# A change to a kernel

A Trainium2 kernel in Tile for eight cores. Each change is traced through the code before it is run; then its result is given, and at the end why.

## The inputs

From the reference program:

~~~python
D_MODEL = 1024
BATCH = 1
SEQ = 2048
DEPTH = 1
N_Q_HEADS = 8
N_KV_HEADS = 2
HEAD_DIM = 64
ATTN_WIDTH = N_Q_HEADS * HEAD_DIM
KV_WIDTH = N_KV_HEADS * HEAD_DIM
WINDOW = 128
BLOCK = 128
ROPE_DIM = HEAD_DIM // 4
ROPE_THETA = 500000.0
SSM_WIDTH = D_MODEL // 2
SSM_GROUP = 16
N_SSM_GROUPS = SSM_WIDTH // SSM_GROUP
SSM_STATE = 64
N_DIRS = 2
DT_MIN = 1e-3
DT_MAX = 1e-1
MIX_WIDTH = ATTN_WIDTH + SSM_WIDTH
IN_WIDTH = ATTN_WIDTH + 2 * KV_WIDTH + SSM_WIDTH
D_FF = 2816
CONV_WIDTH = 3
EPS = 1e-6
kernel_name = "hymba_s5_swa_convffn_encoder"
F32 = jnp.float32
_first_inputs = setup_float32
_narrow_inputs = setup_float32
~~~

The reference program's inputs, by name, type and shape, before any split over the cores:

~~~text
x: bfloat16 [1, 2048, 1024]
norm_mix_g: bfloat16 [1, 1024]
w_in: bfloat16 [1, 1024, 1280]
a_re: bfloat16 [1, 2, 32, 64]
a_im: bfloat16 [1, 2, 32, 64]
log_step: bfloat16 [1, 2, 32]
b_re: bfloat16 [1, 2, 32, 64, 16]
b_im: bfloat16 [1, 2, 32, 64, 16]
c_re: bfloat16 [1, 2, 32, 16, 64]
c_im: bfloat16 [1, 2, 32, 16, 64]
d_skip: bfloat16 [1, 32, 16]
w_glu: bfloat16 [1, 512, 512]
sink: bfloat16 [1, 8]
norm_attn_g: bfloat16 [1, 512]
norm_ssm_g: bfloat16 [1, 512]
w_out: bfloat16 [1, 1024, 1024]
norm_ffn_g: bfloat16 [1, 1024]
w_up: bfloat16 [1, 1024, 5632]
conv_w: bfloat16 [1, 3, 5632]
conv_b: bfloat16 [1, 5632]
w_down: bfloat16 [1, 2816, 1024]
norm_final_g: bfloat16 [1024]
~~~

## The kernel

This version passes the check below. Parts that the changes do not touch are left out, as marked.

~~~python
import math
import numpy as np
import ml_dtypes
from concourse import mybir, bass
from concourse.libnrt import PhysicalAddress, get_dma_mask_from_physical, logical_to_physical_core_id
from concourse.kernels.custom_comms.mesh import tile_mesh_alltoall_device, tile_mesh_allgather_device
A = mybir.AluOpType
AF = mybir.ActivationFunctionType
AX = mybir.AxisListType
BF = mybir.dt.bfloat16
F32 = mybir.dt.float32
I32 = mybir.dt.int32
G8 = [list(range(8))]
AXES = ("core_a", "core_b", "hbm")
NEG = -1.0e30
EPS = 1e-6
def input_shard_spec():
    return {
        "a_re": (None, None, AXES, None), "a_im": (None, None, AXES, None),
        "log_step": (None, None, AXES),
        "b_re": (None, None, AXES, None, None), "b_im": (None, None, AXES, None, None),
        "c_re": (None, None, AXES, None, None), "c_im": (None, None, AXES, None, None),
        "d_skip": (None, AXES, None),
    }
def host_consts():
    bf = ml_dtypes.bfloat16
    c = {}
    K = np.zeros((128, 8, 17), np.float32)
# ... lines 29 to 37 left out
    jv = np.stack([np.arange(256), 255 - np.arange(256)]).astype(np.float32)
    c["jv"] = np.broadcast_to(jv.reshape(1, 512), (128, 512)).astype(bf)
    r = np.array([8 * (i % 16) + 2 * (i // 16 % 4) + i // 64 for i in range(128)])
    ident = np.eye(128, dtype=np.float32)
# ... lines 42 to 52 left out
    em = np.zeros((8, 128, 4, 128), np.float32)
    sel = np.zeros((8, 8, 2), np.float32)
    for R in range(8):
# ... lines 56 to 59 left out
        for base in (0, 64):
# ... lines 61 to 64 left out
        for i, (mm, edge) in enumerate(((mA, 0), (mB, 7), (mB, 0), (mA, 7))):
# ... lines 66 to 84 left out
def kernel(tc, ins, outs):
    nc = tc.nc
    out = outs[0]
    C = {k: nc.inline_tensor(v, name="hc_" + k) for k, v in host_consts().items()}
    x = ins["x"]
    def after(inst, earlier):
        tc.add_manual_dep(inst.ins, earlier.ins.name,
                          mybir.DependencyInfo(mybir.DependencyClass.Sync, mybir.DependencyReason.DATA), reason="order")
    def alltoall(dst, src):
        with tc.collective(replica_groups=G8, shared_outs=[dst], sems=1) as cc:
            inc = cc.remote_dma_broadcast_einops(dst, src, remote_sem=cc.sems[0], rearrange="R p S f -> S p R f")
            cc.wait_inc(cc.sems[0], inc, acquire=[dst])
            return cc.last_trigger
    def rstd(pool, ss, n, scale, name):
        v = pool.tile([128, n], F32, name=name + "v", tag=name + "v")
        nc.vector.tensor_scalar(v[:], ss, scale, EPS, A.mult, A.add)
        sh = pool.tile([128, n], I32, name=name + "s", tag=name + "s")
        nc.vector.tensor_scalar(sh[:], v[:].bitcast(I32), 1, None, A.logical_shift_right)
        y = pool.tile([128, n], I32, name=name + "y", tag=name + "y")
        nc.vector.tensor_scalar(y[:], sh[:], -1.0, float(0x5f3759df), A.mult, A.add)
        yf = y[:].bitcast(F32)
        t = pool.tile([128, n], F32, name=name + "t", tag=name + "t")
        for _ in range(2):
            nc.vector.tensor_tensor(t[:], yf, yf, A.mult)
            nc.vector.tensor_tensor(t[:], t[:], v[:], A.mult)
            nc.vector.tensor_scalar(t[:], t[:], -0.5, 1.5, A.mult, A.add)
            nc.vector.tensor_tensor(yf, yf, t[:], A.mult)
        return yf
    import contextlib
    with contextlib.ExitStack() as st:
        W = st.enter_context(tc.tile_pool(name="W", bufs=1))
        pid = nc.sync.partition_id()
        def wt(name, shape, dt=BF):
            return W.tile(shape, dt, name=name, tag=name)
        xB = [wt("xB%d" % t, [128, 1024]) for t in range(2)]
        PH = contextlib.ExitStack()
        PA = PH.enter_context(tc.tile_pool(name="PA", bufs=1))
        PS = PH.enter_context(tc.tile_pool(name="PSC", bufs=2))
        def pt(name, shape, dt=BF, tag=None):
            return PA.tile(shape, dt, name=name, tag=tag or name)
        xH = [pt("xH%d" % t, [128, 1024]) for t in range(2)]
        c1 = wt("c1", [128, 396])
        ident = c1[:, 0:128]
# ... lines 128 to 135 left out
        for i, nm in enumerate(("a_re", "a_im")):
# ... lines 137 to 151 left out
        for i, nm in enumerate(("b_re", "b_im")):
            for h in range(2):
                nc.sync.dma_start(out=bt[64 * h:64 * h + 64, i], in_=ins[nm][0].rearrange("d g p c -> p (d g) c"))
        for i, nm in enumerate(("c_re", "c_im")):
# ... lines 156 to 161 left out
        mkA = c2[:, 0:128]
        mkB = c2[:, 128:256]
        psw = c2[:, 256:384]
        jv = c2[:, 384:896].rearrange("p (a b) -> p a b", a=2)
# ... lines 166 to 174 left out
        em = pc[:, 1024:1536].rearrange("p (a f) -> p a f", a=4)
# ... lines 176 to 180 left out
        nc.sync.dma_start(out=prow[1][0:44, :], in_=ins["conv_b"][0].rearrange("(a p) -> a p", p=128))
        nc.sync.dma_start(out=prow[1][44:48, :], in_=cw[128:132])
        nc.sync.dma_start(out=prow[2][:], in_=cw[0:128])
        snk = pt("snk", [128, 8])
        nc.sync.dma_start(out=snk[:], in_=ins["sink"][0].unsqueeze(0).broadcast_to([128, 8]))
        w_glu = pt("w_glu", [128, 4, 512])
        w_out = pt("w_out", [128, 8, 1024])
        wup = ins["w_up"][0].rearrange("(k p) n -> p k n", p=128)
        NW = 3
        w_up = {c: [W.tile([128, 8, 256], BF, name="wu%d_%d" % (c, gv)) for gv in range(2)] for c in range(NW)}
        gfin = wt("gfin", [128, 1024])
        wd = ins["w_down"][0].rearrange("(k p) n -> p k n", p=128)
        def load_up(c):
            first = None
            for gv in range(2):
                for h in range(2):
                    i = nc.sync.dma_start(out=w_up[c][gv][:, 4 * h:4 * h + 4, :],
                                          in_=wup[:, 4 * h:4 * h + 4, 2816 * gv + 256 * c:2816 * gv + 256 * c + 256])
                    first = first or i
            return first
        PP = PH.enter_context(tc.psum_pool(name="PP", bufs=1))
        def ps(tag, shape=(128, 512), dt=F32, bufs=None):
            return PP.tile(list(shape), dt, name=tag, tag=tag, bufs=bufs) if bufs else PP.tile(list(shape), dt, name=tag, tag=tag)
        pcol = wt("pcol", [128, 200], F32)
        def cols(lst):
            for i, (o, n) in lst:
                tp = ps("tp", (128, 8, 128), BF, bufs=2)
                nc.tensor.transpose(tp[:, 0, 0:n], prow[i][:], ident[0:n, 0:n])
                nc.vector.tensor_copy(pcol[:, o:o + n], tp[:, 0, 0:n])
        cols(((0, (0, 24)),))
        g_mix = lambda k: pcol[:, k:k + 1]
        g_att = lambda k: pcol[:, 8 + k:9 + k]
        g_ssm = pcol[:, 12:16]
        g_ffn = lambda k: pcol[:, 16 + k:17 + k]
        def cwv(tap, a):
            n = 44 * tap + a
            n = 72 + n if n < 128 else 68 + n - 128
            return pcol[:, n:n + 1]
        cbv = lambda a: pcol[:, 24 + a:25 + a]
        hgs = wt("hgs", [128, 4], F32)
        nc.vector.tensor_scalar(hgs[:], g_ssm, 0.5, None, A.mult)
        tpa = ps("tp", (128, 8, 128), BF, bufs=2)
        nc.tensor.transpose(tpa[:, 0, 0:16], arow[:], ident[0:16, 0:16])
        aa = pt("aa", [128, 2, 8], F32)
        nc.vector.tensor_copy(aa[:], tpa[:, 0, 0:16].rearrange("p (a g) -> p a g", a=2))
        step = pt("step", [128, 8], F32)
        nc.scalar.activation(step[:], lst[:], AF.Exp)
        ar = pt("ar", [128, 8], F32)
        th = pt("th", [128, 8], F32)
        nc.vector.tensor_tensor(ar[:], aa[:, 0, :], step[:], A.mult)
        nc.vector.tensor_tensor(th[:], aa[:, 1, :], step[:], A.mult)
        nc.vector.tensor_scalar(th[:], th[:], 1.0 / (2 * math.pi), None, A.mult)
        mag = pt("mag", [128, 8, 17], F32)
# ... lines 234 to 239 left out
        MAGIC = 12582912.0
        def frac(buf, tmp):
            nc.vector.tensor_scalar(tmp, buf, MAGIC, MAGIC, A.add, A.subtract)
            nc.vector.tensor_tensor(buf, buf, tmp, A.subtract)
# ... lines 244 to 254 left out
        XY = pt("XY", [128, 2, 8, 17])
# ... lines 256 to 261 left out
        def norm1(tiles, dst, quick):
            ss = PS.tile([128, 2], F32, name="ss", tag="ss")
            for t in range(2):
                sq = PA.tile([128, 1024], BF, name="sqs", tag="sqs%d" % t)
                if t == 0:
                    nc.scalar.activation(sq[:], tiles[t][:], AF.Square, accum_out=ss[:, 0:1])
                else:
                    nc.vector.scalar_tensor_tensor(sq[:], tiles[t][:], 1.0, tiles[t][:], A.mult, A.mult, accum_out=ss[:, 1:2])
            if quick:
                r = PS.tile([128, 2], F32, name="n1r", tag="n1r")
                nc.scalar.activation(r[:], ss[:], AF.Sqrt, scale=1.0 / 1024, bias=epst[:])
                nc.vector.reciprocal(r[:], r[:])
            else:
                r = rstd(PS, ss[:], 2, 1.0 / 1024, "n1")
            for t in range(2):
                xn = PS.tile([128, 1024], BF, name="xn", tag="xn")
                nc.vector.tensor_scalar(xn[:], tiles[t][:], r[:, t:t + 1], None, A.mult)
                tp = ps("tp", (128, 8, 128), BF, bufs=2)
                for k in range(8):
                    nc.tensor.transpose(tp[:, k, :], xn[:, 128 * k:128 * k + 128], ident)
                nc.vector.tensor_tensor(dst[:, 0:5, 128 * t:128 * t + 128], tp[:, 0:5, :],
                                        pcol[:, 0:5].unsqueeze(2).to_broadcast([128, 5, 128]), A.mult)
                for k in range(5, 8):
                    nc.scalar.activation(dst[:, k, 128 * t:128 * t + 128], tp[:, k, :], AF.Copy, scale=g_mix(k))
        hp = tc.high_priority()
        hp.__enter__()
        norm1(xB, hTo, True)
        usend = pt("usend", [128, 8, 4, 2, 16])
        for t in range(2):
            pu = ps("mm", bufs=6)
# ... lines 292 to 317 left out
        pdk = ps("mm", bufs=6)
# ... lines 319 to 355 left out
        BP = pt("BP", [128, 8, 16, 16])
        KP = pt("KP", [128, 8, 16, 16])
# ... lines 358 to 363 left out
        wcv = lambda gd: KP[:, gd, (8 if gd < 4 else 0):(16 if gd < 4 else 8), :].rearrange("p a c -> p (a c)")
        def cmul(dst, g0, ng, lo, n, P, eng):
            tm = []
            for i in range(2):
                t = pt("cm", [128, 4, 16, 16], tag=("sqs%d" if eng is nc.vector else "cmg%d") % i)
                eng.tensor_tensor(t[:, 0:ng, 0:n], XY[:, i, g0:g0 + ng, lo:lo + n].unsqueeze(3).to_broadcast([128, ng, n, 16]),
                                  P[:, i, g0:g0 + ng].unsqueeze(2).to_broadcast([128, ng, n, 16]), A.mult)
                tm.append(t)
            eng.tensor_tensor(dst, tm[0][:, 0:ng, 0:n], tm[1][:, 0:ng, 0:n], A.subtract)
        for h in range(2):
            cmul(WBp[:, 4 * h:4 * h + 4, 0:128].rearrange("p g (s c) -> p g s c", c=16), 4 * h, 4, 0, 8, bbh, nc.vector)
        WB = pt("WB", [128, 8, 2, 128])
        tp = ps("tp", (128, 8, 128), BF, bufs=2)
        for gd in range(8):
            nc.tensor.transpose(tp[:, gd, :], WBp[:, gd, 0:128], ident)
        nc.scalar.activation(WB[:, :, 0, :], tp[:], AF.Copy)
        nc.scalar.activation(WB[:, :, 1, 0:64], tp[:, :, 64:128], AF.Copy)
        nc.scalar.activation(WB[:, :, 1, 64:128], tp[:, :, 0:64], AF.Copy, scale=-1.0)
        for h in range(2):
            o = 7 - 7 * h
            cmul(KP[:, 4 * h:4 * h + 4, o:o + 9], 4 * h, 4, 8, 9, cT, nc.gpsimd)
            o = 8 - 8 * h
            src = KP[:, 4 * h:4 * h + 4, o:o + 8].rearrange("p g a c -> p g (a c)")
            nc.vector.tensor_copy(WCp[0:64, 4 * h:4 * h + 4, :], src[64:128])
            nc.vector.tensor_scalar(WCp[64:128, 4 * h:4 * h + 4, :], src[0:64], -1.0, None, A.mult)
        T = pt("T", [128, 4, 128])
        dg = pt("dg", [128, 4, 128])
        for g in range(4):
            nc.vector.tensor_scalar(dg[:, g, :], ident, dsk[:, g:g + 1], None, A.mult)
        for g in range(4):
            tq = ps("mm", bufs=6)
            n = 0
            for d in range(2):
                gd = 4 * d + g
                for s in range(8):
                    lh = BP[:, gd, 7 - s:15 - s, :].rearrange("p a c -> p (a c)")
                    rh = KP[:, gd, 7 + d - s:15 + d - s, :].rearrange("p a c -> p (a c)")
                    nc.tensor.matmul(tq[:, 0:128], lh, rh, start=(n == 0), stop=(n == 15))
                    n += 1
            nc.vector.tensor_tensor(T[:, g, :], tq[:, 0:128], dg[:, g, :], A.add)
        th8 = pt("th8", [128, 8], F32)
        nc.vector.tensor_scalar(th8[:], th[:], 8.0, None, A.mult)
        t8t = pt("t8t", [128, 8], F32)
        frac(th8[:], t8t[:])
        rot = pt("rot", [128, 8, 2, 256])
        nmag = pt("nmag", [128, 1], F32)
        nc.vector.memset(nmag[:], -MAGIC)
        hpi = pt("hpi", [128, 1], F32)
        nc.vector.memset(hpi[:], math.pi / 2)
        for h in range(4):
            p8 = PS.tile([128, 2, 256], F32, name="p8", tag="p8")
            p8t = PS.tile([128, 2, 256], F32, name="p8t", tag="p8t")
            for e in range(2):
                nc.gpsimd.tensor_scalar(p8t[:, e], jv[:, h // 2], th8[:, 2 * h + e:2 * h + e + 1], MAGIC, A.mult, A.add)
            nc.scalar.activation(p8t[:], p8t[:], AF.Identity, bias=nmag[:])
            for e in range(2):
                nc.vector.scalar_tensor_tensor(p8[:, e], jv[:, h // 2], th8[:, 2 * h + e:2 * h + e + 1], p8t[:, e], A.mult, A.subtract)
            nc.scalar.activation(rot[:, 2 * h:2 * h + 2, 1, :], p8[:], AF.Sin, scale=2 * math.pi)
            nc.scalar.activation(p8t[:], p8[:], AF.Abs)
            nc.scalar.activation(rot[:, 2 * h:2 * h + 2, 0, :], p8t[:], AF.Sin, scale=-2 * math.pi, bias=hpi[:])
        U = pt("U", [128, 8, 4, 32])
        nc.vector.transpose(U[:].rearrange("p R g j -> p (R g j)"), urec[:].rearrange("p R n -> p (R n)"))
        SS = pt("SS", [128, 8, 2, 257], tag="w_u")
        nc.gpsimd.memset(SS[:, 0:4, :, 0:1], 0.0)
        nc.gpsimd.memset(SS[:, 4:8, :, 256:257], 0.0)
        for gd in range(8):
            g = gd % 4
            pvv = ps("mm", bufs=6)
            for v in range(2):
                nc.tensor.matmul(pvv[:, 256 * v:256 * v + 256], WB[:, gd, v, :], U[:, :, g, :], start=True, stop=True)
            vs = PS.tile([128, 2, 256], BF, name="vs", tag="vs")
            nc.scalar.activation(vs[:], pvv[:].rearrange("p (v n) -> p v n", v=2), AF.Copy)
            zp = PS.tile([128, 2, 256], BF, name="zp", tag="zp")
            nc.vector.tensor_tensor(zp[:], vs[:], rot[:, gd], A.mult)
            z1 = PS.tile([128, 256], BF, name="z1", tag="z1")
            nc.vector.tensor_tensor(z1[:], zp[:, 0], zp[:, 1], A.add)
            z = PS.tile([128, 256], BF, name="z", tag="z")
# ... lines 441 to 450 left out
            py = ps("mm", bufs=6)
# ... lines 452 to 463 left out
        qT = pt("qT", [128, 4, 2, 128])
        kT = pt("kT", [128, 4, 128])
        V = pt("V", [128, 4, 2, 65])
        nc.gpsimd.memset(V[:], 1.0)
        def rope(raw, dst, tab):
            n = raw.shape[1]
            pr = ps("mm", bufs=6)
            nc.tensor.matmul(pr[:, 0:n], psw, raw, start=True, stop=True)
            a = PS.tile([128, 512], BF, name="ra", tag="ra")
            b = PS.tile([128, 512], BF, name="rb", tag="rb")
            nc.gpsimd.tensor_tensor(a[:, 0:n], raw, tab(0), A.mult)
            nc.vector.tensor_tensor(b[:, 0:n], pr[:, 0:n], tab(1), A.mult)
            nc.vector.tensor_tensor(dst, a[:, 0:n], b[:, 0:n], A.add)
        for m in range(4):
            pq = ps("mm", bufs=6)
# ... lines 479 to 482 left out
            raw = PS.tile([128, 512], BF, name="raw", tag="raw")
# ... lines 484 to 486 left out
        def kvproj(col):
            pk = ps("mm", bufs=6)
# ... lines 489 to 493 left out
            raw = PS.tile([128, 512], BF, name="raw", tag="raw")
# ... lines 495 to 503 left out
        for b in range(4):
            nc.tensor.transpose(tp[:, b, :], raw[:, 128 * b:128 * b + 128], ident)
        nc.vector.tensor_copy(V[:, :, :, 0:64], tp[:, 0:4, :].rearrange("p b (v d) -> p b v d", v=2))
        cols(((1, (24, 48)), (2, (72, 128))))
        mxA = pt("mxA", [128, 2, 4, 256], tag="WBp")
        mixA, sqA = mxA[:, 0], mxA[:, 1]
        ones8 = pt("ones8", [8, 128])
        nc.vector.memset(ones8[:], 1.0)
        s8 = pt("s8", [128, 8], F32)
        nc.vector.tensor_scalar(s8[:], snk[:], 8.0, None, A.mult)
        PTT = pt("PTT", [128, 2, 2, 3, 512], tag="w_qkv")
        for i in range(2):
            mx = PS.tile([128, 8], F32, name="mx", tag="mx")
            for h in range(8):
                m, kv = h % 4, h // 4
                pm = ps("mm", bufs=6)
                lo, hi = 64 * kv, 64 * kv + 64
                nc.tensor.matmul(pm[:, 0:384], qT[lo:hi, m, i, :], kT[lo:hi, i:i + 3, :], start=True, stop=False)
                nc.tensor.matmul(pm[:, 0:128], ident, em[:, 0, :] if i == 0 else mkA, start=False, stop=False)
                nc.tensor.matmul(pm[:, 256:384], ident, em[:, 1, :] if i == 1 else mkB, start=False, stop=True)
                nc.vector.tensor_reduce(mx[:, h:h + 1], pm[:, 0:384], AX.X, A.max)
            mxb = PS.tile([128, 8], BF, name="mxb", tag="mxb")
            nc.vector.tensor_tensor(mxb[:], mx[:], s8[:], A.max)
            tp = ps("tp", (128, 8, 128), BF, bufs=2)
            nc.tensor.transpose(tp[0:8, 0, :], mxb[:], ident)
            nmT = PS.tile([8, 128], BF, name="nmT", tag="nmT")
            nc.vector.tensor_copy(nmT[:], tp[0:8, 0, :])
            nbd = PS.tile([8, 8, 128], BF, name="nbd", tag="nbd")
            nc.vector.tensor_tensor(nbd[:], hb[:], nmT[:].unsqueeze(1).to_broadcast([8, 8, 128]), A.mult)
            esk = PS.tile([128, 8], F32, name="esk", tag="esk")
            nc.vector.tensor_tensor(esk[:], s8[:], mxb[:], A.subtract)
            nc.scalar.activation(esk[:], esk[:], AF.Exp, scale=0.125)
            PT = PTT[:, i]
            for kv in range(2):
                lo, hi = 64 * kv, 64 * kv + 64
                for b in range(3):
                    pst = ps("mm", bufs=6)
                    nc.tensor.matmul(pst[:], kT[lo:hi, i + b, :], qT[lo:hi, :, i, :], start=True, stop=False)
                    if b != 1:
                        mk = (em[:, 2, :] if i == 0 else mkB) if b == 0 else (em[:, 3, :] if i == 1 else mkA)
                        nc.tensor.matmul(pst[:], ident, mk.unsqueeze(1).to_broadcast([128, 4, 128]), start=False, stop=False)
                    nc.tensor.matmul(pst[:], ones8[:], nbd[:, 4 * kv:4 * kv + 4, :], start=False, stop=True)
                    nc.scalar.activation(PT[:, kv, b, :], pst[:], AF.Exp, scale=0.125)
            at = PS.tile([128, 8, 64], BF, name="at", tag="at")
            dn = PS.tile([128, 8], F32, name="dn", tag="dn")
            for kv in range(2):
                po = ps("mm", bufs=6)
                for m in range(4):
                    for b in range(3):
                        nc.tensor.matmul(po[:, 65 * m:65 * m + 65], PT[:, kv, b, 128 * m:128 * m + 128],
                                         V[:, i + b, kv, :], start=(b == 0), stop=(b == 2))
                pov = po[:, 0:260].rearrange("p (m d) -> p m d", m=4)
                d4 = dn[:, 4 * kv:4 * kv + 4]
                nc.vector.tensor_tensor(d4, pov[:, :, 64], esk[:, 4 * kv:4 * kv + 4], A.add)
                nc.vector.reciprocal(d4, d4)
                nc.vector.tensor_tensor(at[:, 4 * kv:4 * kv + 4, :], pov[:, :, 0:64],
                                        d4.unsqueeze(2).to_broadcast([128, 4, 64]), A.mult)
            tp = ps("tp", (128, 8, 128), BF, bufs=2)
            for c in range(4):
                nc.tensor.transpose(tp[:, c, :], at[:].rearrange("p h d -> p (h d)")[:, 128 * c:128 * c + 128], ident)
            perm = lambda a: a.rearrange("p (s i j) -> p i s j", i=2, s=8)[:, i]
            for c in range(4):
                src = tp[:, c, :].rearrange("p (s j) -> p s j", s=8)
                nc.scalar.activation(perm(sqA[:, c, :]), src, AF.Square)
                nc.vector.tensor_scalar(perm(mixA[:, c, :]), src, g_att(c), None, A.mult)
        ysT = pt("ysT", [128, 4, 256])
        yv = yrec[:].rearrange("p R (g t c) -> p (R g) t c", g=4, t=2)
        yp = pt("yp", [128, 2, 512], tag="xH1")
        for t in range(2):
            nc.vector.tensor_copy(yp[:, t].rearrange("p (g c) -> p g c", c=16), yv[:, :, t, :])
            tp = ps("tp", (128, 8, 128), BF, bufs=2)
            for c in range(4):
                nc.tensor.transpose(tp[:, c, :], yp[:, t, 128 * c:128 * c + 128], ident)
            nc.vector.tensor_copy(ysT[:, :, 128 * t:128 * t + 128], tp[:, 0:4, :])
        mxS = pt("mxS", [128, 2, 4, 256], tag="BP")
        mixS, sqS = mxS[:, 0], mxS[:, 1]
        for c in range(4):
            pg = ps("mm", bufs=6)
# ... lines 582 to 584 left out
            th_ = PS.tile([128, 256], F32, name="tnh", tag="tnh")
            nc.scalar.activation(th_[:], pg[:, 0:256], AF.Tanh, scale=0.5)
            g2 = PS.tile([128, 256], BF, name="g2", tag="g2")
            nc.vector.scalar_tensor_tensor(g2[:], th_[:], 1.0, ysT[:, c, :], A.add, A.mult)
            nc.gpsimd.tensor_tensor(sqS[:, c, :], g2[:], g2[:], A.mult)
            nc.vector.tensor_scalar(mixS[:, c, :], g2[:], hgs[:, c:c + 1], None, A.mult)
        ones = pt("ones", [128, 1])
        nc.vector.memset(ones[:], 1.0)
        ssq = pt("ssq", [128, 4], F32)
        for t in range(2):
            pss = ps("mm", bufs=6)
            for w, sq in enumerate((sqA, sqS)):
                for k in range(4):
                    nc.tensor.matmul(pss[:, w:w + 1], sq[:, k, 128 * t:128 * t + 128], ones[:],
                                     start=(k == 0), stop=(k == 3))
            nc.vector.tensor_copy(ssq[:, 2 * t:2 * t + 1], pss[:, 0:1])
            nc.vector.tensor_scalar(ssq[:, 2 * t + 1:2 * t + 2], pss[:, 1:2], 0.25, None, A.mult)
        rst = rstd(PA, ssq[:], 4, 1.0 / 512, "rm")
        x1 = [wt("x1_%d" % t, [128, 1024], F32) for t in range(2)]
        xs = [wt("xs%d" % t, [128, 1024]) for t in range(2)]
        s1 = [wt("s1_%d" % t, [128, 1], F32) for t in range(2)]
        for t in range(2):
            for n in range(2):
                sl = slice(512 * n, 512 * n + 512)
                pa = ps("mm", bufs=6)
                for k in range(4):
                    nc.tensor.matmul(pa[:], mixA[:, k, 128 * t:128 * t + 128], w_out[:, k, sl], start=(k == 0), stop=(k == 3))
                pb = ps("mm", bufs=6)
                for k in range(4):
                    nc.tensor.matmul(pb[:], mixS[:, k, 128 * t:128 * t + 128], w_out[:, 4 + k, sl], start=(k == 0), stop=(k == 3))
                nc.vector.scalar_tensor_tensor(x1[t][:, sl], pa[:], rst[:, 2 * t:2 * t + 1], xB[t][:, sl], A.mult, A.add)
                nc.vector.scalar_tensor_tensor(x1[t][:, sl], pb[:], rst[:, 2 * t + 1:2 * t + 2], x1[t][:, sl], A.mult, A.add)
            sq = pt("sqs", [128, 1024], tag="sqs%d" % t)
            nc.scalar.activation(sq[:], x1[t][:], AF.Square, accum_out=s1[t][:])
            r = rstd(PS, s1[t][:], 1, 1.0 / 1024, "n2")
            nc.vector.tensor_scalar(xs[t][:], x1[t][:], r, None, A.mult)
        PH.close()
        P2 = st.enter_context(tc.tile_pool(name="P2", bufs=1))
        PT2 = st.enter_context(tc.tile_pool(name="PT2", bufs=2))
        Q = st.enter_context(tc.psum_pool(name="Q", bufs=1))
        def qs(tag, shape=(128, 512), dt=F32, bufs=1):
            return Q.tile(list(shape), dt, name=tag, tag=tag, bufs=bufs)
        rec = [P2.tile([8, 1024], BF, name="rec%d" % i) for i in range(2)]
        with tc.collective(replica_groups=G8, shared_outs=[rec[0][:], rec[1][:]], sems=1) as cc:
            inc = cc.remote_dma_broadcast_einops(rec[1][:], xs[0][0:1, :], remote_sem=cc.sems[0], repeat="R o f -> S (R o) f")
            inc += cc.remote_dma_broadcast_einops(rec[0][:], xs[1][127:128, :], remote_sem=cc.sems[0], repeat="R o f -> S (R o) f")
            cc.wait_inc(cc.sems[0], inc, acquire=[rec[0][:], rec[1][:]])
            trig2 = cc.last_trigger
        for c in range(NW, 11):
            w_up[c] = [P2.tile([128, 8, 256], BF, name="wu%d_%d" % (c, gv)) for gv in range(2)]
# ... lines 635 to 637 left out
        w_dn = P2.tile([128, 22, 1024], BF, name="w_dn")
        for c in range(22):
            nc.sync.dma_start(out=w_dn[:, c, :], in_=wd[:, c, :])
        h2 = P2.tile([128, 8, 258], BF, name="h2")
# ... lines 642 to 656 left out
        act = P2.tile([128, 22, 256], BF, name="act")
        for c in range(22):
            cv = []
            for gv in range(2):
# ... lines 661 to 665 left out
                t0 = PT2.tile([128, 256], F32, name="cv%d" % gv, tag="cv%d" % gv)
                nc.scalar.activation(t0[:], pu[:, 1:257], AF.Identity, scale=cwv(1, a), bias=cbv(a))
                nc.vector.scalar_tensor_tensor(t0[:], pu[:, 0:256], cwv(0, a), t0[:], A.mult, A.add)
                nc.vector.scalar_tensor_tensor(t0[:], pu[:, 2:258], cwv(2, a), t0[:], A.mult, A.add)
                cv.append(t0)
            sg = PT2.tile([128, 256], BF, name="sg", tag="sg")
            nc.scalar.activation(sg[:], cv[0][:], AF.Silu)
            nc.gpsimd.tensor_tensor(act[:, c, :].rearrange("p (t q j) -> p j q t", t=2, q=4), sg[:].rearrange("p (j q t) -> p j q t", t=2, q=4),
                                    cv[1][:].rearrange("p (j q t) -> p j q t", t=2, q=4), A.mult)
        every = nc.dram_tensor("every", [2, 8, 128, 1024], BF)
        fos = []
        for t in range(2):
            x2 = P2.tile([128, 1024], F32, name="x2", tag="x2")
            for n in range(2):
                sl = slice(512 * n, 512 * n + 512)
                pd = qs("pd", bufs=2)
                for c in range(22):
                    lh = act[:, c, 128 * t:128 * t + 128]
                    nc.tensor.matmul(pd[:], lh, w_dn[:, c, sl], start=(c == 0), stop=(c == 21))
                nc.vector.tensor_tensor(x2[:, sl], pd[:], x1[t][:, sl], A.add)
            s2 = P2.tile([128, 1], F32, name="s2", tag="s2")
            sq = P2.tile([128, 1024], BF, name="sq2", tag="sq2")
            nc.scalar.activation(sq[:], x2[:], AF.Square, accum_out=s2[:])
            r = rstd(P2, s2[:], 1, 1.0 / 1024, "n3")
            fo = P2.tile([128, 1024], BF, name="fo%d" % t)
            nc.vector.scalar_tensor_tensor(fo[:], x2[:], r, gfin[:], A.mult, A.mult)
            fos.append(fo)
        with tc.collective(replica_groups=G8, shared_outs=[every.ap()], sems=2) as cc:
            for arm in tc.SwitchCoreId([mybir.EngineType.Pool]):
                base = arm.logical - arm.logical % 8
                phys = [logical_to_physical_core_id(base + r, arm.node_id_4) for r in range(8)]
                me = arm.logical % 8
                pa = PhysicalAddress.from_phys(phys[0], node_id=arm.node_id_4)
                for t in range(2):
                    cc.remote_dma(every.ap()[t, me], fos[t][:], remote_sem=cc.sems[t], pid=pa.pnc, routing_id=pa.rid,
                                  dma_engine_mask=get_dma_mask_from_physical(int(arm) % 128, phys[0]))
                if me == 0:
                    for t in range(2):
                        n = sum(bin(get_dma_mask_from_physical(p, phys[0])).count("1") for p in phys)
                        cc.wait_inc(cc.sems[t], n, acquire=[every.ap()[t]])
        with tc.If(pid == 0):
            for t in range(2):
                dst = out[0].rearrange("(R j q t) d -> R t q j d", R=8, q=4, t=2)
                for R in range(8):
                    nc.sync.dma_start(out=dst[R, t], in_=every[t, R].rearrange("(q j) d -> q j d", q=4))
~~~

## The check

Each version is built for the chip and then run in the instruction-level simulator with its race detector on. The run must end, and the outputs must be finite and agree with the reference within bounds. A version can fail by a data race, a semaphore race, a deadlock, NaN or inf, wrong values, a read of memory that it has not written, or a refusal by the build. The simulator fills memory that was never written with NaN and refuses most reads of bytes that still belong to an earlier tile. Tile gives a tile its slot at its first write; tiles of one tag take their slots in the order in which the code first writes them, while other ready work may be reordered; a deadlock over slots is found when the kernel is built.

## Change 1, to the kernel above

~~~diff
--- before.py
+++ after.py
@@ -95,7 +95,7 @@
             inc = cc.remote_dma_broadcast_einops(dst, src, remote_sem=cc.sems[0], rearrange="R p S f -> S p R f")
             cc.wait_inc(cc.sems[0], inc, acquire=[dst])
             return cc.last_trigger
-    def rstd(pool, ss, n, scale, name):
+    def rstd16(pool, ss, n, scale, name):
         v = pool.tile([128, n], F32, name=name + "v", tag=name + "v")
         nc.vector.tensor_scalar(v[:], ss, scale, EPS, A.mult, A.add)
         sh = pool.tile([128, n], I32, name=name + "s", tag=name + "s")
@@ -104,11 +104,13 @@
         nc.vector.tensor_scalar(y[:], sh[:], -1.0, float(0x5f3759df), A.mult, A.add)
         yf = y[:].bitcast(F32)
         t = pool.tile([128, n], F32, name=name + "t", tag=name + "t")
-        for _ in range(2):
-            nc.vector.tensor_tensor(t[:], yf, yf, A.mult)
-            nc.vector.tensor_tensor(t[:], t[:], v[:], A.mult)
-            nc.vector.tensor_scalar(t[:], t[:], -0.5, 1.5, A.mult, A.add)
-            nc.vector.tensor_tensor(yf, yf, t[:], A.mult)
+        for c in (-3.0, -12.0):
+            if n == 1:
+                nc.vector.scalar_tensor_tensor(t[:], yf, yf, v[:], A.mult, A.mult)
+            else:
+                nc.vector.tensor_tensor(t[:], yf, yf, A.mult)
+                nc.vector.tensor_tensor(t[:], t[:], v[:], A.mult)
+            nc.vector.scalar_tensor_tensor(yf, t[:], c, yf, A.add, A.mult)
         return yf
     import contextlib
     with contextlib.ExitStack() as st:
@@ -189,6 +191,7 @@
         NW = 3
         w_up = {c: [W.tile([128, 8, 256], BF, name="wu%d_%d" % (c, gv)) for gv in range(2)] for c in range(NW)}
         gfin = wt("gfin", [128, 1024])
+        gf16 = wt("gf16", [128, 1024])
         wd = ins["w_down"][0].rearrange("(k p) n -> p k n", p=128)
         def load_up(c):
             first = None
@@ -201,6 +204,11 @@
         PP = PH.enter_context(tc.psum_pool(name="PP", bufs=1))
         def ps(tag, shape=(128, 512), dt=F32, bufs=None):
             return PP.tile(list(shape), dt, name=tag, tag=tag, bufs=bufs) if bufs else PP.tile(list(shape), dt, name=tag, tag=tag)
+        wrm = pt("wrm", [128, 512])
+        nc.vector.memset(wrm[:], 0.5)
+        pw = ps("mm", bufs=6)
+        for i in range(18):
+            nc.tensor.matmul(pw[:], wrm[:, 0:128], wrm[:], start=True, stop=True)
         pcol = wt("pcol", [128, 200], F32)
         def cols(lst):
             for i, (o, n) in lst:
@@ -209,7 +217,7 @@
                 nc.vector.tensor_copy(pcol[:, o:o + n], tp[:, 0, 0:n])
         cols(((0, (0, 24)),))
         g_mix = lambda k: pcol[:, k:k + 1]
-        g_att = lambda k: pcol[:, 8 + k:9 + k]
+        g_att = lambda k: gat[:, k:k + 1]
         g_ssm = pcol[:, 12:16]
         g_ffn = lambda k: pcol[:, 16 + k:17 + k]
         def cwv(tap, a):
@@ -218,7 +226,9 @@
             return pcol[:, n:n + 1]
         cbv = lambda a: pcol[:, 24 + a:25 + a]
         hgs = wt("hgs", [128, 4], F32)
-        nc.vector.tensor_scalar(hgs[:], g_ssm, 0.5, None, A.mult)
+        nc.vector.tensor_scalar(hgs[:], g_ssm, 0.03125, None, A.mult)
+        gat = wt("gat", [128, 4], F32)
+        nc.vector.tensor_scalar(gat[:], pcol[:, 8:12], 0.0625, None, A.mult)
         tpa = ps("tp", (128, 8, 128), BF, bufs=2)
         nc.tensor.transpose(tpa[:, 0, 0:16], arow[:], ident[0:16, 0:16])
         aa = pt("aa", [128, 2, 8], F32)
@@ -272,10 +282,10 @@
                 nc.scalar.activation(r[:], ss[:], AF.Sqrt, scale=1.0 / 1024, bias=epst[:])
                 nc.vector.reciprocal(r[:], r[:])
             else:
-                r = rstd(PS, ss[:], 2, 1.0 / 1024, "n1")
+                r = rstd16(PS, ss[:], 2, 1.0 / 1024, "n1")
             for t in range(2):
                 xn = PS.tile([128, 1024], BF, name="xn", tag="xn")
-                nc.vector.tensor_scalar(xn[:], tiles[t][:], r[:, t:t + 1], None, A.mult)
+                nc.vector.tensor_scalar(xn[:], tiles[t][:], r[:, t:t + 1], 1.0 if quick else 0.0625, A.mult, A.mult)
                 tp = ps("tp", (128, 8, 128), BF, bufs=2)
                 for k in range(8):
                     nc.tensor.transpose(tp[:, k, :], xn[:, 128 * k:128 * k + 128], ident)
@@ -379,6 +389,26 @@
         nc.scalar.activation(WB[:, :, 0, :], tp[:], AF.Copy)
         nc.scalar.activation(WB[:, :, 1, 0:64], tp[:, :, 64:128], AF.Copy)
         nc.scalar.activation(WB[:, :, 1, 64:128], tp[:, :, 0:64], AF.Copy, scale=-1.0)
+        th8 = pt("th8", [128, 8], F32)
+        nc.vector.tensor_scalar(th8[:], th[:], 8.0, None, A.mult)
+        t8t = pt("t8t", [128, 8], F32)
+        frac(th8[:], t8t[:])
+        rot = pt("rot", [128, 8, 2, 256])
+        nmag = pt("nmag", [128, 1], F32)
+        nc.vector.memset(nmag[:], -MAGIC)
+        hpi = pt("hpi", [128, 1], F32)
+        nc.vector.memset(hpi[:], math.pi / 2)
+        for h in range(4):
+            p8 = PS.tile([128, 2, 256], F32, name="p8", tag="p8")
+            p8t = PS.tile([128, 2, 256], F32, name="p8t", tag="p8t")
+            for e in range(2):
+                nc.gpsimd.tensor_scalar(p8t[:, e], jv[:, h // 2], th8[:, 2 * h + e:2 * h + e + 1], MAGIC, A.mult, A.add)
+            nc.scalar.activation(p8t[:], p8t[:], AF.Identity, bias=nmag[:])
+            for e in range(2):
+                nc.gpsimd.scalar_tensor_tensor(p8[:, e], jv[:, h // 2], th8[:, 2 * h + e:2 * h + e + 1], p8t[:, e], A.mult, A.subtract)
+            nc.scalar.activation(rot[:, 2 * h:2 * h + 2, 1, :], p8[:], AF.Sin, scale=2 * math.pi)
+            nc.scalar.activation(p8t[:], p8[:], AF.Abs)
+            nc.scalar.activation(rot[:, 2 * h:2 * h + 2, 0, :], p8t[:], AF.Sin, scale=-2 * math.pi, bias=hpi[:])
         for h in range(2):
             o = 7 - 7 * h
             cmul(KP[:, 4 * h:4 * h + 4, o:o + 9], 4 * h, 4, 8, 9, cT, nc.gpsimd)
@@ -401,26 +431,6 @@
                     nc.tensor.matmul(tq[:, 0:128], lh, rh, start=(n == 0), stop=(n == 15))
                     n += 1
             nc.vector.tensor_tensor(T[:, g, :], tq[:, 0:128], dg[:, g, :], A.add)
-        th8 = pt("th8", [128, 8], F32)
-        nc.vector.tensor_scalar(th8[:], th[:], 8.0, None, A.mult)
-        t8t = pt("t8t", [128, 8], F32)
-        frac(th8[:], t8t[:])
-        rot = pt("rot", [128, 8, 2, 256])
-        nmag = pt("nmag", [128, 1], F32)
-        nc.vector.memset(nmag[:], -MAGIC)
-        hpi = pt("hpi", [128, 1], F32)
-        nc.vector.memset(hpi[:], math.pi / 2)
-        for h in range(4):
-            p8 = PS.tile([128, 2, 256], F32, name="p8", tag="p8")
-            p8t = PS.tile([128, 2, 256], F32, name="p8t", tag="p8t")
-            for e in range(2):
-                nc.gpsimd.tensor_scalar(p8t[:, e], jv[:, h // 2], th8[:, 2 * h + e:2 * h + e + 1], MAGIC, A.mult, A.add)
-            nc.scalar.activation(p8t[:], p8t[:], AF.Identity, bias=nmag[:])
-            for e in range(2):
-                nc.vector.scalar_tensor_tensor(p8[:, e], jv[:, h // 2], th8[:, 2 * h + e:2 * h + e + 1], p8t[:, e], A.mult, A.subtract)
-            nc.scalar.activation(rot[:, 2 * h:2 * h + 2, 1, :], p8[:], AF.Sin, scale=2 * math.pi)
-            nc.scalar.activation(p8t[:], p8[:], AF.Abs)
-            nc.scalar.activation(rot[:, 2 * h:2 * h + 2, 0, :], p8t[:], AF.Sin, scale=-2 * math.pi, bias=hpi[:])
         U = pt("U", [128, 8, 4, 32])
         nc.vector.transpose(U[:].rearrange("p R g j -> p (R g j)"), urec[:].rearrange("p R n -> p (R n)"))
         SS = pt("SS", [128, 8, 2, 257], tag="w_u")
@@ -512,16 +522,18 @@
         s8 = pt("s8", [128, 8], F32)
         nc.vector.tensor_scalar(s8[:], snk[:], 8.0, None, A.mult)
         PTT = pt("PTT", [128, 2, 2, 3, 512], tag="w_qkv")
-        for i in range(2):
+        def attention(i):
             mx = PS.tile([128, 8], F32, name="mx", tag="mx")
-            for h in range(8):
-                m, kv = h % 4, h // 4
-                pm = ps("mm", bufs=6)
-                lo, hi = 64 * kv, 64 * kv + 64
-                nc.tensor.matmul(pm[:, 0:384], qT[lo:hi, m, i, :], kT[lo:hi, i:i + 3, :], start=True, stop=False)
-                nc.tensor.matmul(pm[:, 0:128], ident, em[:, 0, :] if i == 0 else mkA, start=False, stop=False)
-                nc.tensor.matmul(pm[:, 256:384], ident, em[:, 1, :] if i == 1 else mkB, start=False, stop=True)
-                nc.vector.tensor_reduce(mx[:, h:h + 1], pm[:, 0:384], AX.X, A.max)
+            for m in range(4):
+                pms = [ps("mm", bufs=6) for _ in range(2)]
+                for kv in range(2):
+                    nc.tensor.matmul(pms[kv][:, 0:384], qT[64 * kv:64 * kv + 64, m, i, :], kT[64 * kv:64 * kv + 64, i:i + 3, :],
+                                     start=True, stop=False)
+                for kv in range(2):
+                    pm = pms[kv]
+                    nc.tensor.matmul(pm[:, 0:128], ident, em[:, 0, :] if i == 0 else mkA, start=False, stop=False)
+                    nc.tensor.matmul(pm[:, 256:384], ident, em[:, 1, :] if i == 1 else mkB, start=False, stop=True)
+                    nc.vector.tensor_reduce(mx[:, 4 * kv + m:4 * kv + m + 1], pm[:, 0:384], AX.X, A.max)
             mxb = PS.tile([128, 8], BF, name="mxb", tag="mxb")
             nc.vector.tensor_tensor(mxb[:], mx[:], s8[:], A.max)
             tp = ps("tp", (128, 8, 128), BF, bufs=2)
@@ -534,16 +546,17 @@
             nc.vector.tensor_tensor(esk[:], s8[:], mxb[:], A.subtract)
             nc.scalar.activation(esk[:], esk[:], AF.Exp, scale=0.125)
             PT = PTT[:, i]
-            for kv in range(2):
-                lo, hi = 64 * kv, 64 * kv + 64
-                for b in range(3):
-                    pst = ps("mm", bufs=6)
-                    nc.tensor.matmul(pst[:], kT[lo:hi, i + b, :], qT[lo:hi, :, i, :], start=True, stop=False)
+            for b in range(3):
+                psts = [ps("mm", bufs=6) for _ in range(2)]
+                for kv in range(2):
+                    nc.tensor.matmul(psts[kv][:], kT[64 * kv:64 * kv + 64, i + b, :], qT[64 * kv:64 * kv + 64, :, i, :],
+                                     start=True, stop=False)
+                for kv in range(2):
                     if b != 1:
                         mk = (em[:, 2, :] if i == 0 else mkB) if b == 0 else (em[:, 3, :] if i == 1 else mkA)
-                        nc.tensor.matmul(pst[:], ident, mk.unsqueeze(1).to_broadcast([128, 4, 128]), start=False, stop=False)
-                    nc.tensor.matmul(pst[:], ones8[:], nbd[:, 4 * kv:4 * kv + 4, :], start=False, stop=True)
-                    nc.scalar.activation(PT[:, kv, b, :], pst[:], AF.Exp, scale=0.125)
+                        nc.tensor.matmul(psts[kv][:], ident, mk.unsqueeze(1).to_broadcast([128, 4, 128]), start=False, stop=False)
+                    nc.tensor.matmul(psts[kv][:], ones8[:], nbd[:, 4 * kv:4 * kv + 4, :], start=False, stop=True)
+                    nc.scalar.activation(PT[:, kv, b, :], psts[kv][:], AF.Exp, scale=0.125)
             at = PS.tile([128, 8, 64], BF, name="at", tag="at")
             dn = PS.tile([128, 8], F32, name="dn", tag="dn")
             for kv in range(2):
@@ -566,6 +579,7 @@
                 src = tp[:, c, :].rearrange("p (s j) -> p s j", s=8)
                 nc.scalar.activation(perm(sqA[:, c, :]), src, AF.Square)
                 nc.vector.tensor_scalar(perm(mixA[:, c, :]), src, g_att(c), None, A.mult)
+        attention(0)
         ysT = pt("ysT", [128, 4, 256])
         yv = yrec[:].rearrange("p R (g t c) -> p (R g) t c", g=4, t=2)
         yp = pt("yp", [128, 2, 512], tag="xH1")
@@ -590,35 +604,36 @@
             nc.vector.tensor_scalar(mixS[:, c, :], g2[:], hgs[:, c:c + 1], None, A.mult)
         ones = pt("ones", [128, 1])
         nc.vector.memset(ones[:], 1.0)
-        ssq = pt("ssq", [128, 4], F32)
-        for t in range(2):
-            pss = ps("mm", bufs=6)
-            for w, sq in enumerate((sqA, sqS)):
-                for k in range(4):
-                    nc.tensor.matmul(pss[:, w:w + 1], sq[:, k, 128 * t:128 * t + 128], ones[:],
-                                     start=(k == 0), stop=(k == 3))
-            nc.vector.tensor_copy(ssq[:, 2 * t:2 * t + 1], pss[:, 0:1])
-            nc.vector.tensor_scalar(ssq[:, 2 * t + 1:2 * t + 2], pss[:, 1:2], 0.25, None, A.mult)
-        rst = rstd(PA, ssq[:], 4, 1.0 / 512, "rm")
         x1 = [wt("x1_%d" % t, [128, 1024], F32) for t in range(2)]
         xs = [wt("xs%d" % t, [128, 1024]) for t in range(2)]
         s1 = [wt("s1_%d" % t, [128, 1], F32) for t in range(2)]
+        def row_scale(sq, nm):
+            pss = ps("mm", bufs=6)
+            for t in range(2):
+                for k in range(4):
+                    nc.tensor.matmul(pss[:, t:t + 1], sq[:, k, 128 * t:128 * t + 128], ones[:], start=(k == 0), stop=(k == 3))
+            return rstd16(PA, pss[:, 0:2], 2, (0.25 if nm == "s" else 1.0) / 512, "rm" + nm)
+        def mix_out(t, n, mixT, k0, r, base):
+            sl = slice(512 * n, 512 * n + 512)
+            pa = ps("mm", bufs=6)
+            for k in range(4):
+                nc.tensor.matmul(pa[:], mixT[:, k, 128 * t:128 * t + 128], w_out[:, k0 + k, sl], start=(k == 0), stop=(k == 3))
+            nc.vector.scalar_tensor_tensor(x1[t][:, sl], pa[:], r[:, t:t + 1], base[:, sl], A.mult, A.add)
+        rs = row_scale(sqS, "s")
         for t in range(2):
             for n in range(2):
-                sl = slice(512 * n, 512 * n + 512)
-                pa = ps("mm", bufs=6)
-                for k in range(4):
-                    nc.tensor.matmul(pa[:], mixA[:, k, 128 * t:128 * t + 128], w_out[:, k, sl], start=(k == 0), stop=(k == 3))
-                pb = ps("mm", bufs=6)
-                for k in range(4):
-                    nc.tensor.matmul(pb[:], mixS[:, k, 128 * t:128 * t + 128], w_out[:, 4 + k, sl], start=(k == 0), stop=(k == 3))
-                nc.vector.scalar_tensor_tensor(x1[t][:, sl], pa[:], rst[:, 2 * t:2 * t + 1], xB[t][:, sl], A.mult, A.add)
-                nc.vector.scalar_tensor_tensor(x1[t][:, sl], pb[:], rst[:, 2 * t + 1:2 * t + 2], x1[t][:, sl], A.mult, A.add)
+                mix_out(t, n, mixS, 4, rs, xB[t])
+        attention(1)
+        ra_ = row_scale(sqA, "a")
+        for t in range(2):
+            for n in range(2):
+                mix_out(t, n, mixA, 0, ra_, x1[t])
             sq = pt("sqs", [128, 1024], tag="sqs%d" % t)
             nc.scalar.activation(sq[:], x1[t][:], AF.Square, accum_out=s1[t][:])
-            r = rstd(PS, s1[t][:], 1, 1.0 / 1024, "n2")
-            nc.vector.tensor_scalar(xs[t][:], x1[t][:], r, None, A.mult)
+            r = rstd16(PS, s1[t][:], 1, 1.0 / 1024, "n2_%d" % t)
+            nc.vector.tensor_scalar(xs[t][:], x1[t][:], r, 0.0625, A.mult, A.mult)
         PH.close()
+        nc.gpsimd.tensor_scalar(gf16[:], gfin[:], 0.0625, None, A.mult)
         P2 = st.enter_context(tc.tile_pool(name="P2", bufs=1))
         PT2 = st.enter_context(tc.tile_pool(name="PT2", bufs=2))
         Q = st.enter_context(tc.psum_pool(name="Q", bufs=1))
@@ -672,7 +687,7 @@
             nc.scalar.activation(sg[:], cv[0][:], AF.Silu)
             nc.gpsimd.tensor_tensor(act[:, c, :].rearrange("p (t q j) -> p j q t", t=2, q=4), sg[:].rearrange("p (j q t) -> p j q t", t=2, q=4),
                                     cv[1][:].rearrange("p (j q t) -> p j q t", t=2, q=4), A.mult)
-        every = nc.dram_tensor("every", [2, 8, 128, 1024], BF)
+        every = nc.dram_tensor("every", [2, 2, 8, 128, 512], BF)
         fos = []
         for t in range(2):
             x2 = P2.tile([128, 1024], F32, name="x2", tag="x2")
@@ -686,25 +701,32 @@
             s2 = P2.tile([128, 1], F32, name="s2", tag="s2")
             sq = P2.tile([128, 1024], BF, name="sq2", tag="sq2")
             nc.scalar.activation(sq[:], x2[:], AF.Square, accum_out=s2[:])
-            r = rstd(P2, s2[:], 1, 1.0 / 1024, "n3")
+            r = rstd16(P2, s2[:], 1, 1.0 / 1024, "n3_%d" % t)
             fo = P2.tile([128, 1024], BF, name="fo%d" % t)
-            nc.vector.scalar_tensor_tensor(fo[:], x2[:], r, gfin[:], A.mult, A.mult)
+            nc.vector.scalar_tensor_tensor(fo[:], x2[:], r, gf16[:], A.mult, A.mult)
             fos.append(fo)
-        with tc.collective(replica_groups=G8, shared_outs=[every.ap()], sems=2) as cc:
+        with tc.collective(replica_groups=G8, shared_outs=[every.ap()], sems=4) as cc:
             for arm in tc.SwitchCoreId([mybir.EngineType.Pool]):
                 base = arm.logical - arm.logical % 8
                 phys = [logical_to_physical_core_id(base + r, arm.node_id_4) for r in range(8)]
                 me = arm.logical % 8
                 pa = PhysicalAddress.from_phys(phys[0], node_id=arm.node_id_4)
-                for t in range(2):
-                    cc.remote_dma(every.ap()[t, me], fos[t][:], remote_sem=cc.sems[t], pid=pa.pnc, routing_id=pa.rid,
-                                  dma_engine_mask=get_dma_mask_from_physical(int(arm) % 128, phys[0]))
-                if me == 0:
+                if me:
                     for t in range(2):
-                        n = sum(bin(get_dma_mask_from_physical(p, phys[0])).count("1") for p in phys)
-                        cc.wait_inc(cc.sems[t], n, acquire=[every.ap()[t]])
+                        for h in range(2):
+                            cc.remote_dma(every.ap()[t, h, me], fos[t][:, 512 * h:512 * h + 512], remote_sem=cc.sems[2 * t + h],
+                                          pid=pa.pnc, routing_id=pa.rid,
+                                          dma_engine_mask=get_dma_mask_from_physical(int(arm) % 128, phys[0]))
+                else:
+                    for t in range(2):
+                        for h in range(2):
+                            n = sum(bin(get_dma_mask_from_physical(p, phys[0])).count("1") for p in phys[1:])
+                            cc.wait_inc(cc.sems[2 * t + h], n, acquire=[every.ap()[t, h]])
         with tc.If(pid == 0):
             for t in range(2):
                 dst = out[0].rearrange("(R j q t) d -> R t q j d", R=8, q=4, t=2)
-                for R in range(8):
-                    nc.sync.dma_start(out=dst[R, t], in_=every[t, R].rearrange("(q j) d -> q j d", q=4))
+                nc.sync.dma_start(out=dst[0, t], in_=fos[t][:])
+                for h in range(2):
+                    for R in range(1, 8):
+                        nc.sync.dma_start(out=dst[R, t, :, :, 512 * h:512 * h + 512],
+                                          in_=every[t, h, R].rearrange("(q j) d -> q j d", q=4))
~~~

### Trace

1. The hunks in order.
- `rstd16`: new Newton constants, with a fused form for n == 1.
- `gf16`: a new W tile of 2048 bytes.
- `wrm`/`pw`: 18 matmuls into one "mm" bank.
- `g_att`, `hgs`, `gat`: gains divided by 16.
- `norm1`: a second multiplier.
- The `rot` block moves ahead of the KP `cmul`, and one op moves to GpSimd.
- `attention(i)`: kv pairs on two "mm" tiles, called at two places.
- `row_scale`, `mix_out`: the S half comes before attention(1), the A half after it.
- Tags `n2_%d` and `n3_%d`; `gf16` is computed after `PH.close()`.
- `every` becomes [2, 2, 8, 128, 512] with four semaphores; core 0 no longer sends and stores `fos` itself.

2. Does `rstd16` give the right number? Take y0, and let y1 = y0(1.5 − 0.5·v·y0²).
- Trip c = −3: t = v·y0², and `yf` becomes (t − 3)·y0 = −2·y1.
- Trip c = −12: t = 4·v·y1², and `yf` becomes (4·v·y1² − 12)(−2·y1) = 16·y2.

The sign is positive and the factor is 16. For n == 1 the pointer scalar is `yf`, [128, 1] fp32, and y·y·v is the same product.

3. Every caller must remove that 16.
- `norm1` multiplies by 0.0625 when not quick and by 1.0 when quick, where r comes from Sqrt and reciprocal.
- n2 multiplies by 0.0625, and n3 uses `gf16`.
- The A half uses `gat` = g/16.
- The S half uses `hgs` = g·0.03125 = (g/2)/16.

`sqA` squares `src` before the gain and `sqS` squares `g2` before `hgs`, so neither sum carries the 1/16. All five uses balance, and a power of two costs bf16 no precision.

4. Who writes the new operands? `gat` reads `pcol[:, 8:12]`, which `cols(((0, (0, 24)),))` fills three statements earlier. `g_att` looks `gat` up only when attention runs. `gf16` reads `gfin` on GpSimd, SBUF to SBUF. The load of `gfin` is in left-out lines and cannot be placed. It has a W slot beside the three prefetched `w_up` pairs, and no printed line shows it loaded later than this read.

5. The warm-up: `wrm` is fully memset before use. The 18 matmuls write `pw[:]`, 512 fp32, exactly one bank, all with start=True. By the Trainium skill's PSUM page, matmuls start and complete in program order, so these writes do not race. Nothing reads `pw`. "mm" has 6 slots and "tp" 2, 8 banks as before; the seventh "mm" tile takes this slot after the last warm-up matmul. No NaN comes from it: 0.5·0.5·128 = 32.

6. The moved `rot` block reads `th`, `jv` and `MAGIC`, all set earlier. Between its old and new places stand the KP `cmul`, `WCp`, `dg` and T. They write KP, the `cmg` temporaries, WCp, dg, the "mm" tiles `tq` and T, none of which the block reads. `p8` and `p8t` are written in the order h = 0..3 with 2 slots; h = 2 waits for h = 0's activations, which need nothing later. Is the moved op legal? `nc.gpsimd.scalar_tensor_tensor` has all operands in SBUF: `jv` bf16, an fp32 [128, 1] scalar, `p8t` fp32. GpSimd's PSUM ban is not met. GpSimd already does a two-op `tensor_scalar` and a `tensor_tensor` here; the Trainium skill does not say whether this combined op is offered there, so a small build risk stays.

7. Attention banks. For m = 0, `pms[0]` and `pms[1]` are separate tiles, hence separate banks. kv 0 reads partitions 0–63 and kv 1 reads 64–127, two row tiles. The skill's PSUM page warns of two row tiles writing one bank; these write two. Each bank gets its start=True over 0:384 first, then the masks. Column `4 * kv + m` equals the old h = 4·kv + m, from 0 to 7. For m = 3 the columns are 3 and 7. The `psts` pairs for b = 0, 1, 2 follow the same pattern; each bank has one start and one stop, with b = 1 skipping the mask.

8. Could the split of attention block on slots? `mxA` and `PTT` are each one tile with one slot, held over both calls. `mxS` (tag BP) and `yp` (tag xH1) are first written between the calls. They wait on the readers of `BP`, which printed lines put before attention, and on those of `xH1`, subject to left-out lines. "mm" users between (`pg`, `pss`, `pa`) end in reads that do not need attention(1). No cycle is found.

9. `row_scale`: `pss[:, 0:1]` finishes its four matmuls before `pss[:, 1:2]` starts. The second start clears bits in the bank, not data, so column 0 survives. Its only PSUM input goes to a VectorE `tensor_scalar`. Scale 0.25/512 for "s" matches the old 0.25 then 1/512. The S pass writes all four x1 quarters from `xB`; the A pass adds into x1 in place, element for element. `row_scale(sqA)` follows both calls, so both `[:, i]` halves exist. Tags `rms*` and `rma*` differ, so `rs` is not overwritten while live.

10. Space: gf16, wrm and small columns add about 3 KiB in the PA phase. That total cannot be formed from the printed lines. In the P2 phase, the printed P2 tiles come to about 140 KB, W about 47 KB and PT2 5 KB, near 192 KB against roughly 208 KiB.

11. The gather. Core 1 sends `fos[0][:, 0:512]` to `every[0, 0, 1]` on sems[0]; core 7 ends with `every[1, 1, 7]` on sems[3]. Shapes are [128, 512] on both sides. Each semaphore has one wait, and its n sums masks over `phys[1:]`, the seven actual senders; core 0's removed send is removed from the count too. No other increment can meet that wait. Readers take R = 1..7 of `every[t, h]`, each inside the acquired region; `every[t, h, 0]` is never written and never read.

12. The new store: `dst[0, t]` is [4, 32, 1024] with row steps 2 (q) and 8 (j), and `fos[t][:]` is [128, 1024]. Does it land right? Flat order gives partition p = 32q + j, the same split as "(q j) d" used for the other cores; 131072 elements on each side. The SBUF side steps partitions in dim 0 only, as the skill's DMA page demands. The ranks differ. Whether the builder insists on equal shapes is not printed; the skill describes copies whose two sides split dims differently, so the chip accepts them. `fos` is local, written by VectorE, and tracked as a tile, so the store is ordered.

13. Weighing: arithmetic, banks, counts and buffer lifetimes close. What remains is unseen builder behaviour: the GpSimd op, the rank mismatch, and the hidden `gfin` load. The riskiest new access is the gather with core 0 left out, closed by `for p in phys[1:]` together with `for R in range(1, 8)`. The forecast is a pass, with a build refusal as the leading alternative.

Verdict before the run: it passes the check (chance of passing: 73 in 100).

### Result

The version was refused by the build.

~~~text
ValueError: I-465: Engine Pool is invalid for TensorScalarPtr instruction. Must be DVE. A scalar_tensor_tensor runs only on the Vector engine (DVE), and the compiler refuses the program. Use nc.vector.scalar_tensor_tensor
~~~

## Trying a fix

Step 6 of the trace raised this build risk. The refused instruction is `nc.gpsimd.scalar_tensor_tensor(p8[:, e], ...)` in the moved `rot` block, which I-465 names as Pool, TensorScalarPtr. It must run on DVE; no other printed line issues this operation on GpSimd.

~~~diff
--- before.py
+++ after.py
@@ -406,5 +406,5 @@
             nc.scalar.activation(p8t[:], p8t[:], AF.Identity, bias=nmag[:])
             for e in range(2):
-                nc.gpsimd.scalar_tensor_tensor(p8[:, e], jv[:, h // 2], th8[:, 2 * h + e:2 * h + e + 1], p8t[:, e], A.mult, A.subtract)
+                nc.vector.scalar_tensor_tensor(p8[:, e], jv[:, h // 2], th8[:, 2 * h + e:2 * h + e + 1], p8t[:, e], A.mult, A.subtract)
             nc.scalar.activation(rot[:, 2 * h:2 * h + 2, 1, :], p8[:], AF.Sin, scale=2 * math.pi)
             nc.scalar.activation(p8t[:], p8[:], AF.Abs)
~~~

The operation returns to the engine that ran it before the change, with the same operands, and the block keeps its new place. No tile, count or byte of space is added. The refusal may have hidden a second fault: `dst[0, t]` has three dimensions and `fos[t][:]` two, and the load of `gfin` is not printed, so its order before `gf16` is only likely. A pass is still the likelier outcome. Chance of passing: 72 in 100.

The patched version was refused by the build.

~~~text
ValueError: After the barrier signal I-2306 (kernel.py:708), a core can reach the end of the program without waiting for the barrier (by arm 4 of any switch_core_id). On that path, issue one of the tc.collective's transfers or signals, or call its wait_entry_barrier.
~~~

### A second try, on top of the first

The first fault is gone: I-465 no longer appears, and the fault it hid shows. Counting from the last hunk's header, kernel.py:708 is `with tc.collective(..., sems=4) as cc:`. Its barrier signal, I-2306, needs a wait on every core's path. Where `me` is 1 to 7, four `cc.remote_dma` calls supply it. Where `me` is 0, only four `cc.wait_inc` calls remain, which declare counts. Arm 4 is likely such an arm; its numbering is not printed. The new `if me:` set this off, since every arm sent before. The `else:` path needs a transfer, a signal or `wait_entry_barrier`, whose `synchronizes` argument is not printed. One transfer in a form that already built is surer. Core 0 sends `every[0, 0, 0]`, and `cc.sems[0]` alone then counts over all of `phys`.

~~~diff
--- before.py
+++ after.py
@@ -719,7 +719,9 @@
                                           dma_engine_mask=get_dma_mask_from_physical(int(arm) % 128, phys[0]))
                 else:
+                    cc.remote_dma(every.ap()[0, 0, 0], fos[0][:, 0:512], remote_sem=cc.sems[0], pid=pa.pnc, routing_id=pa.rid,
+                                  dma_engine_mask=get_dma_mask_from_physical(int(arm) % 128, phys[0]))
                     for t in range(2):
                         for h in range(2):
-                            n = sum(bin(get_dma_mask_from_physical(p, phys[0])).count("1") for p in phys[1:])
+                            n = sum(bin(get_dma_mask_from_physical(p, phys[0])).count("1") for p in (phys if t + h == 0 else phys[1:]))
                             cc.wait_inc(cc.sems[2 * t + h], n, acquire=[every.ap()[t, h]])
         with tc.If(pid == 0):
~~~

Every arm now issues a transfer of the collective, which is what the message asks for, and the self-send has the form that the earlier version used. `cc.sems[0]` gains eight senders' increments and announces eight; the other three keep seven. The slot `every[0, 0, 0]` exists already, so no space is added. The ranks of `dst[0, t]` and `fos[t][:]`, and the unprinted `gfin` load, remain as risks. A pass is likelier than not. Chance of passing: 76 in 100.

The patched version passed the check.

The pass confirms both repairs, and the step between the two runs shows that the Vector line alone removes the first refusal. The patch cures the faults for the check. It gives up part of the change: core 0 again sends one quarter, to `every[0, 0, 0]`, which nothing reads. The message also offers `wait_entry_barrier`, which would need no transfer. The arm's number stays a guess, and the patched version was not run on a chip.

## Why change 1 failed

Two rules decide the case, and both come from the build's messages. A `scalar_tensor_tensor` runs only on the Vector engine; the operands are not at fault, since all lie in SBUF and the ban on GpSimd touching PSUM does not enter. Before the change this operation was on `nc.vector`.

The second fault was hidden by the first. Once a collective has signalled its entry barrier, the build refuses a kernel in which a core can reach the end of the program, by its arm of a `switch_core_id`, without waiting for that barrier, by one of the collective's transfers or signals or by the explicit wait. `cc.wait_inc` only declares a count and executes nothing by default, so it does not meet the rule. Before the change the two sends in each arm met it, core 0's sends to itself included. Taking core 0's sends out left its arm with correct counts and no wait for the barrier.

On a chip. The build refuses this version, so no program exists and nothing reaches a chip.

The trace in hindsight. The forecast was wrong. Step 6 reached the right line, `nc.gpsimd.scalar_tensor_tensor`, and asked whether it is legal. It left only "a small build risk", because GpSimd "already does a two-op `tensor_scalar` and a `tensor_tensor` here"; having both operations is no evidence for their combination. In the printed kernel before the change every `scalar_tensor_tensor` is on `nc.vector`, so the new pair of engine and operation had no precedent. Step 13 named the GpSimd op among the open doubts and a build refusal as the leading alternative, but still forecast a pass.

Step 11 checked the counts after core 0's sends were removed, but did not ask what else those sends did in core 0's arm. They were its wait for the entry barrier. Step 13 called the gather the riskiest new access, which was the right place, and held it closed by `for p in phys[1:]` and `for R in range(1, 8)`; counts and reads could not close it.

Two doubts close with the pass: the patched version keeps both the store from `fos[t][:]` to `dst[0, t]`, with its unequal ranks, and the read of `gfin` for `gf16`. Step 4's "three statements earlier" is a miscount, since the `gat` write stands ten statements after `cols(((0, (0, 24)),))`; the order it relies on holds.

To carry over. When a change moves an operation to another engine, check that exact operation on that engine; a `scalar_tensor_tensor` is Vector only, even where GpSimd runs `tensor_scalar` and `tensor_tensor` on the same tiles. When a change takes a core's sends out of a collective, check that its path still waits for the entry barrier, as well as that the counts agree.
